# A change to a kernel

A Trainium2 kernel in Tile. Each change is traced through the code before it is run; then its result is given, and at the end why.

## The inputs

From the reference program:

~~~python
D_MODEL = 1024
BATCH = 1
SEQ = 4096
DEPTH = 1
DEC_BATCH = 8
DEC_SEQ = 8
PAST_LEN = 16384
PAGE_SIZE = 128
HEAD_DIM = 64
D_RWKV = D_MODEL // 2
D_ATTN = D_MODEL - D_RWKV
N_RWKV_HEADS = D_RWKV // HEAD_DIM
N_Q_HEADS = D_ATTN // HEAD_DIM
N_KV_HEADS = 2
Q_PER_KV = N_Q_HEADS // N_KV_HEADS
WINDOW = 128
D_DECAY_LORA = 64
D_AAA_LORA = 64
D_PLE = 256
D_SHIFT = 3 * D_RWKV + D_DECAY_LORA + D_AAA_LORA
D_KV = N_KV_HEADS * HEAD_DIM
D_IN = D_SHIFT + D_RWKV + D_ATTN + 2 * D_KV + D_ATTN
NORM_EPS = 1e-6
LNX_EPS = 64e-5
NEG_INF = -1e30
kernel_name = 'hymba_rwkv7_swa_sink_step'
_first_inputs = setup_inputs
_narrow_inputs = setup_inputs
~~~

The reference program's inputs, by name, type and shape:

~~~text
x_prompt: float32 [1, 4096, 1024]
x_sample: float32 [8, 8, 1024]
state_rwkv: float32 [1, 8, 8, 64, 64]
state_shift: float32 [1, 8, 1, 1664]
cache_k: float32 [1, 8, 128, 2, 64]
cache_v: float32 [1, 8, 128, 2, 64]
p_prompt: float32 [1, 1, 4096, 256]
p_sample: float32 [1, 8, 8, 256]
g_norm: float32 [1, 1024]
w_in: float32 [1, 1024, 3456]
mu_shift: float32 [1, 1664]
w0: float32 [1, 512]
w_dec2: float32 [1, 64, 512]
a0: float32 [1, 512]
w_a2: float32 [1, 64, 512]
k_k: float32 [1, 512]
k_a: float32 [1, 512]
r_k: float32 [1, 8, 64]
lnx_w: float32 [1, 512]
lnx_b: float32 [1, 512]
q_norm_w: float32 [1, 64]
k_norm_w: float32 [1, 64]
sinks: float32 [1, 8]
w_out: float32 [1, 1024, 1024]
g_ple: float32 [1, 1024]
w_ple_gate: float32 [1, 1024, 1024]
w_ple_proj: float32 [1, 256, 1024]
~~~

## The kernel

This version passes the check below. Parts that the changes do not touch are left out, as marked.

~~~python
import heapq
from contextlib import ExitStack
import numpy as np
import concourse.bass as bass
import concourse.tile as tile
from concourse import mybir
from concourse.masks import make_identity
from concourse._compat import with_exitstack
F32 = mybir.dt.float32
F32R = mybir.dt.float32r
F16 = mybir.dt.float16
BF16 = mybir.dt.bfloat16
I32 = mybir.dt.int32
U32 = mybir.dt.uint32
# ... lines 15 to 24 left out
GN = 2
AB = 5
SUP = 256
# ... lines 28 to 31 left out
RSQRT_MAGIC = 1597463007.0
V_MU = 0
V_W0 = 13
V_A0 = 17
V_KK = 21
V_KA = 25
V_RK = 29
V_GN = 33
V_GP = 41
# ... lines 41 to 54 stand in the diff
def shape_constants():
    r = np.arange(128)[:, None] % 64
    c = np.arange(64)[None, :]
    f = lambda m: np.broadcast_to(m, (128, m.shape[1])).astype(np.float32)
    cm = np.zeros((128, M_ALL), np.float32)
    def put(col, m):
        cm[:, col:col + m.shape[1]] = f(m)
# ... lines 62 to 70 stand in the diff
    for i, b in enumerate((1, 2, 4, 8, 16, 32)):
        put(M_LEV + 64 * i, f((r // (2 * b) == c // (2 * b)) & (r // b != c // b) & (c < r)) - eye)
    t = np.arange(SUP)[None, :]
    put(M_RST, f(t % CH != 0))
    put(M_RSTS, f(c % 8 != 0))
    put(M_IND, (np.arange(128)[:, None] // 64 == np.arange(2)[None, :]))
    put(M_BROW, f(r // 8 == np.arange(8)[None, :]))
    q = np.arange(128)[:, None]
# ... lines 79 to 81 left out
class Pools:
    def __init__(self, by_tag, other):
        self.by_tag, self.other = by_tag, other
    def tile(self, shape, dt, tag, **kw):
        return self.by_tag.get(tag, self.other).tile(shape, dt, tag=tag, **kw)
# ... lines 87 to 107 left out
def hybrid_step(ctx: ExitStack, tc: tile.TileContext, I, O):
    nc = tc.nc
    T = I["x"].shape[0]
    NSUP = T // SUP
    NT = T // 128
    vec, act, pool, pe, sync = nc.vector, nc.scalar, nc.gpsimd, nc.tensor, nc.sync
    cst = ctx.enter_context(tc.tile_pool(name="cst", bufs=1))
    drp = ctx.enter_context(tc.tile_pool(name="drp", bufs=1, space=DRAM))
    def bc(ap, n):
        return ap.rearrange("p (a o) -> p a o", o=1).to_broadcast([ap.shape[0], ap.shape[1], n])
    def bcm(ap, n):
        return ap.rearrange("p (o a) -> p o a", o=1).to_broadcast([ap.shape[0], n, ap.shape[1]])
# ... lines 120 to 122 left out
    with tc.high_priority(offset=3000):
        sync.dma_start(vecs, I["vecs"])
    def vcol(c):
        return vecs[:, c:c + 1]
    wsl = ctx.enter_context(tc.tile_pool(name="wsl", bufs=1))
# ... lines 128 to 131 left out
    y_d = [drp.tile([SUP, 512], F32, name=f"y_d{j}") for j in range(NSUP)]
    y_d.append(drp.tile([NS, 512], F32, name="y_ds"))
    q_d = [drp.tile([128, NQ], F32, name=f"q_d{i}") for i in range(NT)]
    q_d.append(drp.tile([NS, NQ], F32, name="q_ds"))
    z_d = [drp.tile([128, DM], F32, name=f"z_d{i}") for i in range(NT)]
    z_d.append(drp.tile([NS, DM], F32, name="z_ds"))
    def together(calls, after=()):
        for i, (out, lhs, rhs) in enumerate(calls):
            ins = pe.matmul(out, lhs, rhs, start=True, stop=True)
            follow(ins, i, after)
    def alternate(a, b):
        return [x for pair in zip(a, b) for x in pair]
    def follow(ins, i, after=()):
# ... lines 145 to 150 left out
    def rsqrt_steps(tmp, x, y, scale, floor_, eps, who=""):
        p, n = x.shape[0], x.shape[1]
        xx = tmp.tile([128, 10], F32, tag="rs_x" + who, name="rs_x", bufs=2)[:p, :n]
        xh = tmp.tile([128, 10], F32, tag="rs_h" + who, name="rs_h", bufs=2)[:p, :n]
        t = tmp.tile([128, 10], F32, tag="rs_t" + who, name="rs_t", bufs=2)[:p, :n]
        a = tmp.tile([128, 10], F32, tag="rs_a" + who, name="rs_a", bufs=2)[:p, :n]
# ... lines 157 to 161 left out
        pool.tensor_scalar(xh, xx, -0.5, 0.0, ALU.mult, ALU.add)
        for it in range(3):
            pool.tensor_tensor(t, a, a, ALU.mult)
            pool.tensor_tensor(t, t, xh, ALU.mult)
            pool.tensor_scalar(t, t, 1.0, 1.5, ALU.mult, ALU.add)
            pool.tensor_tensor(y if it == 2 else a, t, a, ALU.mult)
    def rsqrt_column(tmp, x, y, scale, eps):
        p = x.shape[0]
# ... lines 170 to 176 left out
    def col_max(tmp, ps, mx, out):
        m = tmp.tile([128, 1], F32, tag="cm_m", name="cm_m", bufs=1)
        vec.tensor_reduce(m, mx, AX.X, ALU.max, apply_absolute_value=True)
        vec.tensor_scalar(m, m, 1e-30, None, ALU.max)
        ex = tmp.tile([128, 256], F32, tag="nex", name="cm_x", bufs=1)[:, 0:128]
# ... lines 182 to 184 left out
    def weight_scale(tmp, psum, mx, g, ng, col, post):
        if g is not None:
            m3 = mx.rearrange("p (g k) -> p g k", k=KT)
            vec.tensor_tensor(m3, m3, bcm(g, ng), ALU.mult)
        top = tmp.tile([128, 1], F32, tag="sw_t", name="sw_t", bufs=1)
# ... lines 190 to 192 left out
        gs = tmp.tile([128, KT], F32, tag="sw_g", name="sw_g", bufs=2)
# ... lines 194 to 200 left out
    def split(st, gs, hi, lo):
        act.activation(hi, st, AF.Copy, scale=gs)
        vec.scalar_tensor_tensor(lo, st, gs, hi, ALU.mult, ALU.subtract)
    def resident_weights(tmp, psum, W, src, groups, gcol, temp, cols, post):
        parts, S = {}, []
        for i, (a, b) in enumerate(groups):
# ... lines 207 to 210 left out
            def peak(k, d):
                if k == 0:
                    d["mx"] = tmp.tile([128, KT], F32, tag="sw_r", name="sw_r", bufs=4)
# ... lines 214 to 216 left out
            def convert(k, d, i=i, a=a, b=b):
                st, gs = d[k], d["gs"][:, k:k + 1]
                v = W[k][:, a:b].bitcast(F16)
# ... lines 220 to 226 left out
    def streamed_weights(tmp, psum, src, c0, groups, gcol, col, post, after=None):
# ... lines 228 to 237 left out
        def peak(k, g):
            if not d:
                d["mx"] = tmp.tile([128, 2 * KT], F32, tag="sw_m", name="sw_m", bufs=1)
# ... lines 241 to 249 left out
        def convert(k, g):
            a, b = groups[g]
            st = fetch(k, g)
            w = wsl.tile([128, 512], F32, tag="parts", name="parts", bufs=2).bitcast(F16)[:, 0:2 * (b - a)].rearrange(
# ... lines 254 to 256 left out
            if k % 2 == 0:
                wd[k // 2, g] = drp.tile([128, 2, 2, b - a], F16, name=f"wd{col}_{k}{g}")
# ... lines 259 to 263 left out
    def read_weights(wd, kk, g):
        n = wd[kk, g].shape[-1]
        w = ring().rearrange("p k n -> p (k n)").bitcast(F16)[:, 0:4 * n].rearrange("p (k i n) -> p k i n", k=2, i=2)
# ... lines 267 to 270 left out
    def embed_scales(tmp, psum):
        srcs = [(0, I["pT"], k, a, min(a + 512, T)) for k in range(2) for a in range(0, T, 512)]
        srcs += [(0, I["psT"], k, 0, NS) for k in range(2)]
        srcs += [(1, I["w_proj"], k, a, a + 512) for k in range(2) for a in (0, 512)]
        d, L = {}, []
        first = [min(i for i, x in enumerate(srcs) if x[0] == w) for w in range(2)] + [len(srcs)]
        def peak(i, w, src, k, a, b):
            if not d:
                d["mx"] = tmp.tile([128, 2 * KT + 8], F32, tag="sw_p", name="sw_p", bufs=1)
# ... lines 280 to 282 left out
        def scale():
            top = tmp.tile([128, 2], F32, tag="sw_q", name="sw_q", bufs=1)
# ... lines 285 to 290 left out
        for i, x in enumerate(srcs):
# ... lines 292 to 294 left out
    def phase1():
        with ExitStack() as es:
            sp = [es.enter_context(tc.tile_pool(name=f"p1{n}", bufs=2)) for n in "bcde"]
            ck = es.enter_context(tc.tile_pool(name="p1k", bufs=1))
            pg = es.enter_context(tc.tile_pool(name="p1g", bufs=1, space=PSUM))
            pw = es.enter_context(tc.tile_pool(name="p1w", bufs=1, space=PSUM))
            pm = es.enter_context(tc.tile_pool(name="p1m", bufs=2, space=PSUM))
            pi = es.enter_context(tc.tile_pool(name="p1i", bufs=2, space=PSUM))
            pc = es.enter_context(tc.tile_pool(name="p1h", bufs=1, space=PSUM))
            py = es.enter_context(tc.tile_pool(name="p1y", bufs=1, space=PSUM))
            cm = ck.tile([128, M_END], F32, name="cm")
            sync.dma_start(cm, I["masks"][:, 0:M_END])
# ... lines 307 to 322 stand in the diff
            def more_mbd():
                t = [wsl.tile([128, 512], F32, tag="prep", name="mbd", bufs=2).bitcast(F16).rearrange(
                    "p (m t) -> p m t", t=128) for i in range(2)]
# ... lines 326 to 333 stand in the diff
            vec.tensor_scalar(dv[:, 17:21], vecs[:, V_A0:V_A0 + 4], 0.5, None, ALU.mult)
            vec.tensor_scalar(dv[:, 21:25], vecs[:, V_KA:V_KA + 4], 0.5, None, ALU.mult)
# ... lines 336 to 348 stand in the diff
            sync.dma_start(lnb, I["lnx_b"])
            shin = ck.tile([128, NFB, 8], F32, name="shin")
            sync.dma_start(shin, I["shift"])
            carry = ck.tile([128, NFB], F32, name="carry")
            pool.memset(carry, 0.0)
# ... lines 354 to 360 stand in the diff
            for a in range(M_END, M_ALL, 512):
                b = min(a + 512, M_ALL)
                t = sb.tile([128, 512], F32, tag="z", name="mt")
                sync.dma_start(t[:, 0:b - a], I["masks"][:, a:b])
                vec.tensor_copy(cm16[:, a - M_END:b - M_END], t[:, 0:b - a])
            LAST = {}
            D1 = (0, 10, 12, 14)
            def temp1(i, k):
                if i > 1 and k < KT - 1:
                    return None
                if i == 0:
                    tag, bufs = ("AR", AB) if k < AB else ("UV", 3)
                else:
                    tag, bufs = ("TM", "LA")[k // 4] if i == 1 else "Ar", 4
                return sb.tile([128, 512], F32, tag=tag, name="wt", bufs=bufs)
            steps1, W1 = resident_weights(sb, mps, WS, I["w_in"], G1, V_GN, temp1, D1, 1.0 / XS)
            steps2, wdq = streamed_weights(sb, mps, I["w_in"], DSH, G2, V_GN, 2, 1.0 / XS)
            steps3, wdz = streamed_weights(sb, mps, I["w_in"], DSH + NQ, G3, V_GN, 4, 1.0 / XS)
            steps4, wdo = streamed_weights(sb, mps, I["w_out"], 0, G3, None, 6, 0.5, LAST)
            steps5, wdg = streamed_weights(sb, mps, I["w_gate"], 0, G3, V_GP, 8, 1.0 / XS, LAST)
# ... lines 381 to 387 left out
            def group_tile(u, key, shape, bufs):
                g = GD.setdefault(u // GN, {})
                if key not in g:
                    g[key] = sb.tile(shape, F32, tag=key, name=key, bufs=bufs)
# ... lines 392 to 398 left out
            NEXT = dict(zip(ORDER, ORDER[1:]))
# ... lines 400 to 402 left out
            SD = {}
            READM = []
            def info(j):
                smp = j == NSUP
                return smp, (NS if smp else SUP), (1 if smp else 4)
            def x_tok(j, h):
                smp, n, nch = info(j)
                n = NS if smp else 128
                if j == ORDER[0]:
                    xt = sb.tile([128, 256], F32, tag="krv"[h % 3], name="xtok", bufs=3)[:n]
                else:
                    xt = sb.tile([128, 256], F32, tag="xtok", name="xtok", bufs=XT)[:n]
                r0 = 0 if smp else j * SUP + 128 * (h // 4)
                sync.dma_start(xt, I["xs" if smp else "x"][r0:r0 + n, 256 * (h % 4):256 * (h % 4) + 256])
                SD.setdefault(j, {})["x", h] = xt
            def x_feat(j, k):
                smp, n, nch = info(j)
                xf = sb.tile([128, 2, SUP], F32, tag="xf", name="xf", bufs=2)[:, :, :n]
                src = I["xsT"] if smp else I["xT"][:, j * SUP:(j + 1) * SUP]
                sync.dma_start(xf, src[128 * k:128 * k + 256].rearrange("(k p) t -> p k t", p=128))
                SD.setdefault(j, {})["xf", k] = xf
            def x_stats(j):
                L = []
                smp, n, nch = info(j)
                d = SD.setdefault(j, {})
                np_ = NS if smp else 128
                nh = 1 if smp else 2
                ss2 = sb.tile([128, 2, 4], F32, tag="ss2", name="ss2")[:np_, :nh]
                ss = sb.tile([128, 2], F32, tag="ss", name="ss")[:np_, :nh]
                def sq(h):
                    act.activation(d["x", h], d["x", h], AF.Square, accum_out=ss2[:, h // 4, h % 4:h % 4 + 1])
# ... lines 434 to 437 left out
                rs = sb.tile([128, 2], F32, tag="rs", name="rs")[:np_, :nh]
                def rstd():
                    vec.tensor_reduce(ss, ss2, AX.X, ALU.add)
                    rsqrt_steps(sb, ss, rs, 1.0 / DM, None, 1e-6)
                L.append((3.0, rstd))
                def spread():
                    ps = pg.tile([128, SUP], F32, tag="g", name="rb_ps")
                    for h in range(nh):
                        ex = sb.tile([128, 128], F32, tag="rex", name="rex", bufs=1)
                        vec.tensor_copy(ex[:np_], rs[:, h:h + 1].to_broadcast([np_, 128]))
                        pe.transpose(ps[:, h * 128:h * 128 + np_], ex[:np_], ident[:np_, :np_])
                    rb = sb.tile([128, SUP], F32, tag="rb", name="rb", bufs=1)[:, :n]
                    act.activation(rb, ps[:, :n], AF.Copy, scale=XS)
                    d["rb"] = rb
                L.append((1.0, spread))
                return L
            def x_split(j, k):
                smp, n, nch = info(j)
                d = SD[j]
                xf, rb = d["xf", k], d["rb"]
                t, bufs = ("s", 4) if smp else ("", XB)
                xh = sb.tile([128, 2, n], F16, tag="xh" + t, name="xh", bufs=bufs)
                xl = sb.tile([128, 2, n], F16, tag="xl" + t, name="xl", bufs=bufs)
                vec.tensor_tensor(xf, xf, bcm(rb, 2), ALU.mult)
                act.activation(xh, xf, AF.Copy)
                vec.tensor_tensor(xl, xf, xh, ALU.subtract)
                for i in range(2):
                    d["xh", k + i], d["xl", k + i] = xh[:, i], xl[:, i]
                if k + 4 < KT:
                    x_feat(j, k + 4)
            def gemm(j, blk, fin):
                smp, n, nch = info(j)
                st = {}
                def part(k):
                    if k == 0:
                        st["ps"] = pg.tile([128, SUP], F32, tag="g", name="g_ps")[:, :n]
                    xh, xl = SD[j]["xh", k], SD[j]["xl", k]
                    pos = 0 if blk == 12 else 3 * (blk % 4) + (2, 1, 3)[blk // 4]
                    grp = max(pos - 1, 0) // 3
                    wh, wl = W1[k, grp]
                    c = 128 * pos - G1[grp][0]
                    cs = slice(c, c + 128)
                    ps = st["ps"]
                    pe.matmul(ps, wh[:, cs], xh, start=k == 0, stop=False)
                    pe.matmul(ps, wh[:, cs], xl, start=False, stop=False)
                    LAST["g"] = pe.matmul(ps, wl[:, cs], xh, start=False, stop=k == KT - 1)
# ... lines 484 to 489 left out
            def shift(j, blk, ps, out):
                smp, n, nch = info(j)
# ... lines 492 to 494 left out
                act.activation(out, ps, AF.Copy, scale=om)
                if smp:
                    pv = ps.rearrange("p (b t) -> p b t", t=8)
                    ov = out.rearrange("p (b t) -> p b t", t=8)
                    vec.scalar_tensor_tensor(ov[:, :, 1:8], pv[:, :, 0:7], mud, ov[:, :, 1:8], ALU.mult, ALU.add)
                    vec.scalar_tensor_tensor(ov[:, :, 0], shin[:, blk, :], mu, ov[:, :, 0], ALU.mult, ALU.add)
                    act.activation(shin[:, blk, :], pv[:, :, 7], AF.Copy, scale=d1)
                else:
                    vec.scalar_tensor_tensor(out[:, 1:n], ps[:, 0:n - 1], mud, out[:, 1:n], ALU.mult, ALU.add)
                    vec.scalar_tensor_tensor(out[:, 0:1], carry[:, blk:blk + 1], mu, out[:, 0:1], ALU.mult, ALU.add)
                    act.activation(carry[:, blk:blk + 1], ps[:, n - 1:n], AF.Copy, scale=d1)
# ... lines 506 to 519 stand in the diff
                        shift(j, blk, ps, t)
# ... lines 521 to 534 stand in the diff
                    READM.append(act.activation(ta, ps2, AF.Tanh, scale=0.5, bias=dcol(17 + p)))
                    d["L"], d["ta"] = th, ta
                    pool.tensor_scalar(th, th, -0.5 * EXP_M_HALF, -0.5 * EXP_M_HALF, ALU.mult, ALU.add)
                L = gemm(j, 12, lora)
                for p in range(4):
                    L += gemm(j, 4 + p, fin(p, "k", 4 + p))
                    L.append((0.0, lambda p=p: dec(p)))
                    L += gemm(j, p, fin(p, "r", p))
                    last = gemm(j, 8 + p, fin(p, "v", 8 + p))
                    L += last
                return L
            def stage_w(j):
                halves = [(j, 0), (j, 1)] + ([(NSUP, 0)] if j == ORDER[0] else [])
                L = []
                def part(k, i, g, st):
                    jj, h = halves[i]
                    d, m = SD[jj], NS if jj == NSUP else 128
                    if k == 0:
                        st["ps"] = pw.tile([128, 512], F32, tag="w", name="w_ps")[:m, :st["n"]]
                    if i == 0 and k % 2 == 0:
                        st["w", k // 2] = read_weights(wdq if g < 2 else wdz, k // 2, g % 2)
                    xh, xl = d["xh", k][:, 128 * h:128 * h + m], d["xl", k][:, 128 * h:128 * h + m]
# ... lines 557 to 559 left out
                    for x, i in ((xh, 0), (xl, 0), (xh, 1)):
                        for a in range(0, st["n"], c):
                            pe.matmul(st["ps"][:, a:a + c], x, w[:, k % 2, i, a:a + c], start=k == 0 and x is xh and i == 0 and a == 0, stop=k == KT - 1 and i == 1 and a + c == st["n"])
                def fin(i, g, st):
# ... lines 564 to 566 left out
                    if g < 2:
                        act.activation(z, st["ps"], AF.Copy, scale=dsc[:m, 2:3])
                    else:
                        act.activation(z, st["ps"], AF.Tanh, scale=dsc[:m, 5:6])
                        vec.scalar_tensor_tensor(z, z, 1.0, st["ps"], ALU.add, ALU.mult)
                    act.dma_start((q_d if g < 2 else z_d)[i][:, a:b], z)
                for g, (a, b) in enumerate(G2 + G3):
                    st = {"n": b - a}
                    for i, (jj, h) in enumerate(halves):
# ... lines 576 to 585 left out
            def stage_c(u):
                j, p = units[u]
                smp, n, nch = info(j)
                d = UD[u]
                nb = 8 if smp else 4
                sg = n // nb
                hw = NS if smp else 128
                nh = 1 if smp else 2
# ... lines 594 to 596 left out
                def s1():
                    sq = sb.tile([128, SUP], F32, tag="fc", name="sq", bufs=2)[:, :n]
# ... lines 599 to 601 left out
                    vec.tensor_tensor_scan(lw, rsts if smp else rst, lw, 0.0, ALU.mult, ALU.add)
# ... lines 603 to 612 left out
                def s3():
# ... lines 614 to 622 left out
                    f = sb.tile([128, SUP], F32, tag="fc", name="fac", bufs=2)[:, :n]
# ... lines 624 to 627 left out
                def s3a():
                    d["k2"] = sb.tile([128, SUP], F32, tag="k2", name="k2", bufs=1)[:, :n]
                L.append((0.0, s3a))
                L.append((1.0, s3))
                def s4():
                    AR = sb.tile([128, 4, 2, CH], F32, tag="AR", name="AR", bufs=AB)
                    BK = sb.tile([128, 4, 2, CH], F32, tag="BK", name="BK", bufs=3)
                    d["AR"], d["BK"] = AR, BK
                    if smp:
# ... lines 637 to 643 left out
                    for q in range(2):
                        qs = slice(64 * q, 64 * q + 64)
                        d["w_ab"].append(pool.tensor_tensor(bk[1 - q][qs], c_seg(d["k2"])[qs], c_seg(d["L"])[qs], ALU.mult))
                    vec.scalar_tensor_tensor(d["r"], d["r"], vcol(V_RK + p), d["k2"], ALU.mult, ALU.mult)
                L.append((1.0, s4))
                def s5():
                    ex = sb.tile([128, 256], F32, tag="nex", name="nex", bufs=1).rearrange(
# ... lines 651 to 653 left out
                    ps = pm.tile([128, SUP], F32, tag="m", name="nb_ps")
# ... lines 655 to 659 left out
                def s6():
                    vec.tensor_tensor(d["ta"], d["ta"], d["k"], ALU.mult)
                    d["w_ab"].append(vec.tensor_tensor(d["art"], c_seg(d["k"]), d["P"][:, :, 0:sg], ALU.mult))
                    for q in range(2):
                        qs = slice(64 * q, 64 * q + 64)
                        d["w_ab"].append(vec.tensor_tensor(d["bk"][q][qs], c_seg(d["ta"])[qs], c_seg(d["L"])[qs], ALU.mult))
                L.append((1.0, s6))
                def s8():
# ... lines 668 to 670 left out
                    bo = group_tile(u, "bo", [128, GN, nch], 3)
                    for q in range(2):
                        os_ = slice(64 - 64 * q, 128 - 64 * q)
                        for h in range(min(nch, 2)):
                            last = act.activation(bo[os_, h::2], pb[64 * h:64 * h + 64, :nh, q], AF.Copy)
# ... lines 676 to 678 left out
                def s9():
# ... lines 680 to 684 left out
                    if smp:
                        d["s0"] = (UV.rearrange("p c q f -> p (c q f)")[:, 128:512].rearrange("p (b v) -> p b v", v=64),
                                   d["AR"][:, 1])
                        src = I["srwkv"][p].rearrange("p (b v) -> p b v", v=64)
                        sync.dma_start(d["s0"][0], src[:, 0:6])
                        sync.dma_start(d["s0"][1], src[:, 6:8])
                    for q in range(2):
                        os_ = slice(64 - 64 * q, 128 - 64 * q)
                        for r in range(min(nch, 2)):
                            last = act.activation(UV[os_, r:nch:2, q, :],
                                                  ps[64 * r:64 * r + 64, :nh, 64 * q:64 * q + 64], AF.Copy)
# ... lines 696 to 698 left out
            HALF = [slice(0, 64), slice(64, 128)]
            READ = []
            def stage_d(g):
                us = [g * GN + i for i in range(GN)]
                j = units[us[0]][0]
                smp, n, nch = info(j)
                ds = [UD[u] for u in us]
                d = GD[g]
                nb = GN * nch
                L = []
                def a0():
                    for e in ds:
                        e["LA"] = sb.tile([128, 2, 4, 64], F32, tag="LA", name="LA", bufs=4)
                        e["Ar"] = sb.tile([128, 2, 4, 64], F32, tag="Ar", name="Ar", bufs=4)
                    d["Nf"] = nf[1 if smp else 0]
                L.append((0.0, a0))
                def with_states(e):
                    ps = pi.tile([128, 8, 2, 8], F32, tag="i", name="x_ps")
                    AR = e["AR"]
                    for b in range(8):
                        sv = e["s0"][0][:, b] if b < 6 else e["s0"][1][:, b - 6]
                        for qs in HALF:
                            pe.matmul(ps[qs, b], sv[qs], AR[qs, 0, :, 8 * b:8 * b + 8], start=True, stop=True)
                    READ.append(act.activation(AR[:, 2].rearrange("p i (b t) -> p b i t", t=8), ps, AF.Copy))
                if smp:
                    for e in ds:
                        L.append((0.5, lambda e=e: with_states(e)))
                def tmat(i):
                    e = ds[i]
                    pss = [pm.tile([128, 4, 128], F32, tag="m", name="t_ps") for q in range(2)]
# ... lines 729 to 742 stand in the diff
                            act.activation(e["LA"][qs, q], e["AR"][qs, :, 0, :], AF.Copy)
                for i in range(GN):
                    L.append((1.76, lambda i=i: tmat(i)))
                def m0():
                    Nf = d["Nf"][:, :nb]
                    if j == LATER and len(mbd) == 1:
                        more_mbd()
                    M = d["M"] = [x[:, :nb] for x in mbd[g % len(mbd)]]
                    for q, hs in enumerate(HALF):
                        own = slice(64 * q, 64 * q + 64)
                        act.activation(M[0][hs, :, own], Nf[hs], AF.Copy)
                        vec.tensor_tensor(M[1][hs, :, own], Nf[hs], M[0][hs, :, own], ALU.subtract)
                    if len(mbd) > 1:
                        DG = wsl.tile([128, 512], F32, tag="parts", name="DG", bufs=2).bitcast(F16).rearrange(
                            "p (a m t) -> p a m t", a=2, t=64)
                    else:
                        DG = sb.tile([128, 2, GN * 4, 64], F16, tag="DG", name="DG", bufs=2)[:, :, :nb]
                    vec.tensor_tensor(DG[:, 1], Nf, bcm(mg1, nb), ALU.mult)
                    d["DG"] = DG
                L.append((1.2, m0))
                def tmt(e):
                    ps = pm.tile([128, 4, 128], F32, tag="m", name="bk_ps")
                    for c in range(nch):
                        pe.transpose(ps[:, c, :], e["BK"][:, c].rearrange("p a t -> p (a t)"), ident)
                    e["TM"] = sb.tile([128, 4, 2, 64], F32, tag="TM", name="TM", bufs=4)
                    READM.append(act.activation(e["TM"][:, :nch].rearrange("p c q f -> p c (q f)"), ps[:, :nch], AF.Copy))
                for e in ds:
                    L.append((0.45, lambda e=e: tmt(e)))
                def mm(ps, lhs, rhs, fixed=False):
                    return [(ps[hs, m, :], lhs[hs, m, :], rhs[hs] if fixed else rhs[hs, m, :])
                            for m in range(nb) for hs in HALF]
                def mmd(ps, part, rhs):
                    together([(ps[:, m, :], d["M"][part][:, m], rhs(m)) for m in range(nb)])
                def mm2(ps, lhs1, lhs2, rhs, after):
                    i = 0
                    for m in range(nb):
                        for lhs, first in ((lhs1, True), (lhs2, False)):
                            for hs in HALF:
                                follow(pe.matmul(ps[hs, m, :], lhs[hs, m, :], rhs[hs, m, :], start=first, stop=not first),
# ... lines 782 to 785 left out
                def f16t(tag, bufs):
                    return sb.tile([128, GN * 4, 64], F16, tag=tag, name=tag, bufs=bufs)[:, :nb]
                def lev1():
                    ps = psn()
                    mmd(ps, 0, lambda m: eye16)
                    READ.append(vec.tensor_tensor(d["DG"][:, 0], ps, bcm(msk[1], nb), ALU.mult))
                L.append((0.6, lev1))
                def levz(b):
# ... lines 794 to 796 left out
                    READ.append(vec.tensor_tensor(Z, ps, bcm(msk[b], nb), ALU.mult))
                    d["Z"] = Z
                def levd(b):
                    DG, Z = d["DG"], d["Z"]
                    DN = sb.tile([128, 2, GN * 4, 64], F16, tag="DG", name="DG", bufs=2)[:, :, :nb]
                    p0, p1 = psn("dg_ps"), psn("dg_ps")
                    together(alternate(mm(p1, Z, DG[:, 1]), mm(p0, DG[:, 1], Z)), READ[-2:])
                    READ.append(act.activation(DN[:, 0], p0, AF.Copy))
                    READ.append(act.activation(DN[:, 1], p1, AF.Copy))
                    d["DG"] = DN
                levels = (2, 4) if smp else (2, 4, 8, 16, 32)
# ... lines 808 to 811 left out
                def lastd():
# ... lines 813 to 815 left out
                    READ.append(act.activation(d["D6"], ps, AF.Copy))
                L.append((0.6, lastd))
                def nz():
# ... lines 819 to 824 left out
                    READ.append(vec.tensor_tensor(Zf, ps, bcm(mfin, nb), ALU.mult))
                    d["Zf"] = Zf
                L.append((1.2, nz))
                def lastg():
                    ps = psn()
                    together(mm(ps, d["D6"], eye16, fixed=True))
                    d["G6"], d["Zh"], d["Zl"] = f16t("G6", 1), f16t("Z", 3), f16t("Zl", 1)
                    d["w_z"] = [act.activation(d["G6"], ps, AF.Copy)]
                    READ.append(d["w_z"][0])
                    act.activation(d["Zh"], d["Zf"], AF.Copy)
                    d["w_z"].append(vec.tensor_tensor(d["Zl"], d["Zf"], d["Zh"], ALU.subtract))
                L.append((0.6, lastg))
                def ng():
# ... lines 838 to 840 left out
                    READ.append(act.activation(G, ps, AF.Copy))
# ... lines 842 to 844 left out
            def stage_e(g):
                us = [g * GN + i for i in range(GN)]
                j = units[us[0]][0]
                smp, n, nch = info(j)
# ... lines 849 to 852 left out
                nb = GN * nch
                L = []
                UV, G, P = d["UV"], d["G"], d["Pe"]
                def y0():
                    d["yc"] = sb.tile([128, GN * 4, 64], F32, tag="yc", name="yc", bufs=1)[:, :nb]
                    d["y"] = d["yc"].rearrange("p (i c) f -> p i c f", c=nch)
                    d["ybank"] = py.tile([128, 2, 2, GN, 64], F32, tag="y", name="y_ps")
                    for q, hs in enumerate(HALF):
                        if smp:
                            pool.memset(UV[hs, :, 0, q], 0.0)
                        else:
                            d["w_uv"] = [act.activation(UV[hs, :, 0, q], S[sg][hs], AF.Copy)]
# ... lines 865 to 867 left out
                def u0(c):
                    ps = chunk_ps("u0_ps")
                    together([(ps[hs, i], e["LA"][:, q, c], UV[:, i, c, q])
                              for i, e in enumerate(ds) for q, hs in enumerate(HALF)], d["w_uv"])
                    us_ = sb.tile([128, GN, 64], F32, tag="us", name="us", bufs=1)
                    act.activation(us_, ps, AF.Copy)
                    d["us"] = us_
                def u1(c):
                    ps = chunk_ps("u1_ps")
                    d["yps"] = d["ybank"][:, c % 2]
                    together(alternate([(ps[hs, i], G[hs, i * nch + c, :], d["us"][hs, i])
                                        for i in range(GN) for hs in HALF],
                                       [(d["yps"][HALF[1 - q], 0, i], e["AR"][hs, c, 1, :], UV[hs, i, c, q])
                                        for i, e in enumerate(ds) for q, hs in enumerate(HALF)]))
                    for q, hs in enumerate(HALF):
                        d["w_uv"] = [act.activation(UV[hs, :, c, q], ps[hs], AF.Copy)]
                def st_(c):
                    ps = chunk_ps("s_ps")
                    together(alternate([(ps[hs, i], e["TM"][:, c, q], UV[:, i, c, q])
                                        for i, e in enumerate(ds) for q, hs in enumerate(HALF)],
                                       [(d["yps"][HALF[1 - q], 1, i], e["Ar"][:, q, c], UV[:, i, c, q])
                                        for i, e in enumerate(ds) for q in range(2)]), d["w_uv"])
                    t = sb.tile([128, GN, 64], F32, tag="sp", name="sp", bufs=1)
                    vec.tensor_tensor(t, ps, S[sg], ALU.add)
                    if c + 1 < nch:
                        for q, hs in enumerate(HALF):
# ... lines 894 to 900 left out
                def sample(i):
                    e, p = ds[i], pairs[i]
                    LA, Ar, AR, BK, TM = (e[x] for x in ("LA", "Ar", "AR", "BK", "TM"))
# ... lines 904 to 908 left out
                    for q in range(2):
                        qs, X = HALF[q], AR[HALF[q], 2]
# ... lines 911 to 953 left out
                def n2():
# ... lines 955 to 958 left out
                    rs = sb.tile([128, GN * 4], F32, tag="yrs", name="yrs")[:, :nb]
# ... lines 960 to 962 left out
                def n3():
# ... lines 964 to 966 left out
                    for q in range(2):
                        os_ = HALF[1 - q]
# ... lines 969 to 974 left out
                    for i, p in enumerate(pairs):
                        cs, ms = slice(64 * p, 64 * p + 64), slice(i * nch, i * nch + nch)
# ... lines 977 to 1034 left out
            for j in ORDER:
                smp = j == NSUP
# ... lines 1037 to 1071 left out
    def phase_b():
        with ExitStack() as es:
            sp = [es.enter_context(tc.tile_pool(name=f"p2{n}", bufs=2)) for n in "naoh"]
# ... lines 1075 to 1077 left out
            class One:
                def tile(self, shape, dt, name):
                    return sp[0].tile(shape, dt, name=name, bufs=1)
            ck = One()
# ... lines 1082 to 1154 left out
            def stage_n(i):
# ... lines 1156 to 1158 left out
                def ssq():
                    sq = sb.tile([128, 640], F32, tag="sq", name="sq", bufs=1)[:n]
                    act.activation(sq, d["qkv"][:, 0:640], AF.Square)
                    ss = sb.tile([128, 16], F32, tag="ss", name="ss")[:n, :10]
# ... lines 1163 to 1219 left out
                def f():
                    d["qT"] = sb.tile([128, 8, 128], F16, tag="qT", name="qT")
                    sync.dma_start_transpose(out=d["qT"], in_=d["q16"].rearrange("p h a d -> p (h a d)"))
                    d["kT"] = sb.tile([128, 2, 2, 128], F16, tag="kT", name="kT", bufs=3)
                    sync.dma_start_transpose(out=d["kT"].rearrange("p g h t -> p (g h) t"),
                                             in_=d["k16"].rearrange("p g h a d -> p (g h a d)"))
# ... lines 1226 to 1241 left out
                        pp = pq.tile([128, 4, 128], F32, tag="sp", name="sp_ps")
# ... lines 1243 to 1308 left out
            def stage_s():
# ... lines 1310 to 1313 left out
                def kv():
# ... lines 1315 to 1327 left out
                    qs = sb.tile([128, 8, 4, 8], F32, tag="Pc", name="qs")
# ... lines 1329 to 1360 left out
                def pv():
# ... lines 1362 to 1379 left out
                    os_ = wsl.tile([128, 512], F32, tag="prep", name="osm", bufs=2)[:, 0:256].rearrange("p (b t) -> p b t", t=64)
# ... lines 1381 to 1403 left out
            def gemm(get, nk, n, L, fin):
                st = {}
                def part(k):
                    if k == 0:
                        st["ps"] = pg.tile([128, 512], F32, tag="g", name="g_ps")[:n]
                    h, l, wh, wl = get(k)
                    pe.matmul(st["ps"], h, wh, start=k == 0, stop=False)
                    pe.matmul(st["ps"], h, wl, start=False, stop=False)
                def low(k):
                    h, l, wh, wl = get(k)
# ... lines 1414 to 1421 left out
            def stage_o(i):
# ... lines 1423 to 1445 left out
                def fin(c):
                    def f(ps):
                        cs = slice(512 * c, 512 * c + 512)
                        if c == 0:
                            d["h"] = sb.tile([128, DM], F32, tag="h", name="h")[:n]
                        vec.scalar_tensor_tensor(d["h"][:, cs], ps, d["od"], d["x"][:, cs], ALU.mult, ALU.add)
                        if c == 1:
                            ss = sb.tile([128, 2], F32, tag="hs", name="hs")[:n, :1]
                            sq = sb.tile([128, DM], BF16, tag="sh", name="hsq")[:n]
                            act.activation(sq, d["h"], AF.Square, accum_out=ss)
                            rs = sb.tile([128, 2], F32, tag="hr", name="hr")[:n, :1]
                            rsqrt_column(sb, ss, rs, 1.0 / DM / XS / XS, 1e-6 / XS / XS)
                            d["th"], d["tl"] = split(d["h"], rs, n)
                            psplit()
# ... lines 1460 to 1463 left out
            def stage_h(i):
# ... lines 1465 to 1468 left out
                    def f(ps):
                        d["g", c] = sb.tile([128, 512], F32, tag="gt", name="gt")[:n]
                        act.activation(d["g", c], ps, AF.Tanh, scale=dsc[:n, 9:10])
                    return f
                def ple(c):
                    def f(ps):
                        cs = slice(512 * c, 512 * c + 512)
                        t = d["g", c]
                        vec.scalar_tensor_tensor(t, t, 1.0, ps, ALU.add, ALU.mult)
                        vec.scalar_tensor_tensor(t, t, dsc[:n, 18:19], d["h"][:, cs], ALU.mult, ALU.add)
                        dst = O["ys"] if i == NT else O["y"][i * 128:(i + 1) * 128]
                        sync.dma_start(dst[:, cs], t)
# ... lines 1481 to 1503 left out
def build(nc, shapes_in, shapes_out):
    I = {k: nc.dram_tensor(f"in_{k}_dram", s, F32, kind="ExternalInput").ap() for k, s in shapes_in.items()}
# ... lines 1506 to 1571 left out
~~~

## The check

Each version is built for the chip and then run in the instruction-level simulator with its race detector on. The run must end, and the outputs must be finite and agree with the reference within bounds. A version can fail by a data race, a semaphore race, a deadlock, NaN or inf, wrong values, a read of memory that it has not written, or a refusal by the build. The simulator fills memory that was never written with NaN and refuses most reads of bytes that still belong to an earlier tile. Tile gives a tile its slot at its first write; tiles of one tag take their slots in the order in which the code first writes them, while other ready work may be reordered; a deadlock over slots is found when the kernel is built.

## Change 1, to the kernel above

~~~diff
--- before.py
+++ after.py
@@ -41,14 +41,16 @@
 V_QN = 49
 NVEC = 50
 M_LR = 0
-M_LRS = 128
-M_EYE = 256
-M_FIN = 320
-M_G1 = 384
-M_IND = 448
+M_LRS = 64
+M_IND = 128
 M_BROW = M_IND + 2
 M_END = M_BROW + 8
-M_LEV = M_END
+M_LRU = M_END
+M_LRSU = M_LRU + 64
+M_EYE = M_LRSU + 64
+M_FIN = M_EYE + 64
+M_G1 = M_FIN + 64
+M_LEV = M_G1 + 64
 M_RST = M_LEV + 6 * 64
 M_RSTS = M_RST + SUP
 M_ALL = M_RSTS + NS
@@ -62,9 +64,9 @@
     eye = f(r == c)
     seg = f(r // 8 == c // 8)
     put(M_LR, f(r < c))
-    put(M_LR + 64, f(r <= c))
+    put(M_LRU, f(r <= c))
     put(M_LRS, f(r < c) * seg)
-    put(M_LRS + 64, f(r <= c) * seg)
+    put(M_LRSU, f(r <= c) * seg)
     put(M_EYE, eye)
     put(M_FIN, f(c < r) - eye)
     put(M_G1, f((r // 2 == c // 2) & (r < c)) - eye)
@@ -307,16 +309,16 @@
             cm16 = ck.tile([128, M_ALL - M_END], F16, name="cm16")
             def mk(c, w=64):
                 return cm[:, c:c + w]
-            mlr, mlrs = mk(M_LR, 128), mk(M_LRS, 128)
-            eye, mfin, mg1 = mk(M_EYE), mk(M_FIN), mk(M_G1)
             mk16 = lambda c, w: cm16[:, c - M_END:c - M_END + w]
+            mlr, mlrs = (mk(M_LR), mk16(M_LRU, 64)), (mk(M_LRS), mk16(M_LRSU, 64))
+            eye16, mfin, mg1 = mk16(M_EYE, 64), mk16(M_FIN, 64), mk16(M_G1, 64)
             msk = {b: mk16(M_LEV + 64 * i, 64) for i, b in enumerate((1, 2, 4, 8, 16, 32))}
             rst, rsts = mk16(M_RST, SUP), mk16(M_RSTS, NS)
             ind2, brow = mk(M_IND, 2), mk(M_BROW, 8)
             nf = [ck.tile([128, GN * (4 if i == 0 else 1), 64], F32, name=f"nf{i}") for i in range(2)]
             for t in nf:
                 pool.memset(t, 0.0)
-                vec.tensor_tensor(t, t, bcm(eye, t.shape[1]), ALU.subtract)
+                vec.tensor_tensor(t, t, bcm(eye16, t.shape[1]), ALU.subtract)
             mb0 = ck.tile([128, 2, GN * 4, 128], F16, name="mbd")
             pool.memset(mb0, 0.0)
             mbd = [[mb0[:, i] for i in range(2)]]
@@ -326,8 +328,6 @@
                 for x in t:
                     pool.memset(x, 0.0)
                 mbd.append(t)
-            eye16 = ck.tile([128, 64], F16, name="eye16")
-            vec.tensor_copy(eye16, eye)
             dv = ck.tile([128, 42], F32, name="dv")
             vec.tensor_scalar(dv[:, 0:13], vecs[:, V_MU:V_MU + 13], -1.0, 1.0, ALU.mult, ALU.add)
             vec.tensor_scalar(dv[:, 13:17], vecs[:, V_W0:V_W0 + 4], 0.5, None, ALU.mult)
@@ -336,13 +336,14 @@
             vec.tensor_scalar(dv[:, 25:29], vecs[:, V_KA:V_KA + 4], -0.5, 1.0, ALU.mult, ALU.add)
             def dcol(c):
                 return dv[:, c:c + 1]
-            wlh = ck.tile([128, 512], F32R, name="wlh")
-            wll = ck.tile([128, 512], F32R, name="wll")
-            wl = sp[0].tile([128, 512], F32, tag="z", name="wl")
-            sync.dma_start(wl[0:64], I["w_dec2"])
-            sync.dma_start(wl[64:128], I["w_a2"])
-            act.activation(wlh, wl, AF.Copy)
-            vec.tensor_tensor(wll, wl, wlh.bitcast(F32), ALU.subtract)
+            wlr = []
+            for x in ("w_dec2", "w_a2"):
+                w2 = ck.tile([128, 512], F32R, name=x)
+                wl = sp[0].tile([128, 512], F32, tag="z", name="wl")
+                sync.dma_start(wl[0:64], I[x])
+                act.activation(w2[0:64], wl[0:64], AF.Copy)
+                vec.tensor_tensor(w2[64:128], wl[0:64], w2[0:64].bitcast(F32), ALU.subtract)
+                wlr.append(w2)
             lnw = ck.tile([128, 256], F32, name="lnw")
             sync.dma_start(lnw, I["lnx_w"])
             lnb = ck.tile([128, 256], F32, name="lnb")
@@ -354,7 +355,7 @@
             G1 = [(0, 512), (512, 896), (896, 1280), (1280, DSH)]
             G2 = [(0, 384), (384, NQ)]
             mps = lambda: pm.tile([128, 128], F32, tag="m", name="cm_ps")
-            tags = [("z sw_m sw_t sw_g sw_r sw_p sw_q cm_m rex xtok xf ss2 ss rs rb xh xl xhs xls rs_x rs_h rs_t rs_a lor t1 t2", sp[0]),
+            tags = [("z sw_m sw_t sw_g sw_r sw_p sw_q cm_m rex xtok xf ss2 ss rs rb xh xl xhs xls rs_x rs_h rs_t rs_a t10 t11 t20 t21", sp[0]),
                     ("k r v L ta fc nk rs_xc rs_hc rs_tc rs_ac k2 P nex", sp[1]),
                     ("BK DG Z D6 Zf G6 Zl", sp[2])]
             sb = Pools({t: p for names, p in tags for t in names.split()}, sp[3])
@@ -506,14 +507,19 @@
             def stage_b(j):
                 smp, n, nch = info(j)
                 def lora(ps):
-                    lr = sb.tile([128, SUP], F32, tag="lor", name="lor", bufs=1)[:, :n]
+                    lr = sb.tile([128, SUP], F32, tag="nex", name="lor", bufs=1)[:, :n]
                     shift(j, 12, ps, lr)
                     act.activation(lr[0:64], lr[0:64], AF.Tanh)
-                    t1 = sb.tile([128, SUP], F32R, tag="t1", name="t1", bufs=1)[:, :n]
-                    t2 = sb.tile([128, SUP], F32R, tag="t2", name="t2", bufs=1)[:, :n]
-                    act.activation(t1, lr, AF.Copy)
-                    vec.tensor_tensor(t2, lr, t1.bitcast(F32), ALU.subtract)
-                    SD[j]["lor"] = t1, t2
+                    SD[j]["lor"] = []
+                    for i, hs in enumerate((slice(0, 64), slice(64, 128))):
+                        t1 = sb.tile([128, SUP], F32R, tag=f"t1{i}", name="t1", bufs=1)[:, :n]
+                        t2 = sb.tile([128, SUP], F32R, tag=f"t2{i}", name="t2", bufs=1)[:, :n]
+                        os_ = slice(64 - 64 * i, 128 - 64 * i)
+                        act.activation(t1[hs], lr[hs], AF.Copy)
+                        act.activation(t1[os_], lr[hs], AF.Copy)
+                        vec.tensor_tensor(t2[hs], lr[hs], t1[hs].bitcast(F32), ALU.subtract)
+                        vec.tensor_tensor(t2[os_], lr[hs], t1[hs].bitcast(F32), ALU.subtract)
+                        SD[j]["lor"].append((t1, t2))
                 def fin(p, key, blk):
                     def f(ps):
                         t = sb.tile([128, SUP], F32, tag=key, name=key, bufs=3)[:, :n]
@@ -521,14 +527,13 @@
                         UD.setdefault(4 * j + p, {})[key] = t
                     return f
                 def dec(p):
-                    t1, t2 = SD[j]["lor"]
                     d = UD[4 * j + p]
                     ps = pm.tile([128, SUP], F32, tag="m", name="d_ps")[:, :n]
                     ps2 = pm.tile([128, SUP], F32, tag="m", name="a_ps")[:, :n]
                     cs = slice(p * 128, p * 128 + 128)
-                    for i, (w, t) in enumerate(((wlh, t1), (wlh, t2), (wll, t1))):
-                        for o, hs in ((ps, slice(0, 64)), (ps2, slice(64, 128))):
-                            pe.matmul(o, w[hs, cs], t[hs], start=i == 0, stop=i == 2)
+                    for o, w, ts in zip((ps, ps2), wlr, SD[j]["lor"]):
+                        for i, t in enumerate(ts):
+                            pe.matmul(o, w[:, cs], t, start=i == 0, stop=i == 1)
                     th = sb.tile([128, SUP], F32, tag="L", name="L")[:, :n]
                     READM.append(act.activation(th, ps, AF.Tanh, scale=0.5, bias=dcol(13 + p)))
                     ta = sb.tile([128, SUP], F32, tag="ta", name="ta")[:, :n]
@@ -729,14 +734,14 @@
                     together([(pss[q][:, c, :], e["BK"][qs, c].rearrange("p a t -> p (a t)"),
                                e["AR"][qs, c].rearrange("p a t -> p (a t)"))
                               for c in range(nch) for q, qs in enumerate(HALF)], e["w_ab"] + READM[-2:])
-                    mk_ = mlrs if smp else mlr
+                    mk0, mk1 = mlrs if smp else mlr
                     for q, qs in enumerate(HALF):
                         os_, ps = HALF[1 - q], pss[q]
-                        vec.copy_predicated(d["Nf"][qs, i * nch:(i + 1) * nch], bcm(mk_[qs, 0:64].bitcast(U32), nch),
+                        vec.copy_predicated(d["Nf"][qs, i * nch:(i + 1) * nch], bcm(mk0[qs].bitcast(U32), nch),
                                             ps[qs, :nch, 0:64])
-                        vec.tensor_tensor(e["LA"][os_, q, :nch], ps[os_, :nch, 0:64], bcm(mk_[os_, 0:64], nch), ALU.mult)
+                        vec.tensor_tensor(e["LA"][os_, q, :nch], ps[os_, :nch, 0:64], bcm(mk0[os_], nch), ALU.mult)
                         READM.append(vec.tensor_tensor(e["Ar"][:, q, :nch], ps[:, :nch, 64:128],
-                                                      bcm(mk_[:, 64:128], nch), ALU.mult))
+                                                      bcm(mk1, nch), ALU.mult))
                         if smp:
                             pool.memset(e["LA"][qs, q, :nch], 0.0)
                         else:
~~~

### Trace

1. The diff in order.
 - Constants: `M_LR`, `M_LRS`, `M_IND` and `M_BROW` stay below `M_END`. `M_LRU`, `M_LRSU`, `M_EYE`, `M_FIN` and `M_G1` move above it.
 - `shape_constants`: two `put` columns are renamed.
 - Mask views in `phase1`: `mlr`/`mlrs` become pairs; `eye16`, `mfin` and `mg1` become F16 views of `cm16`; the `nf` subtraction takes `eye16`.
 - The separate `eye16` tile and its copy from `eye` are removed.
 - `wlh`/`wll` become two F32R tiles in `wlr`, hi in partitions 0-63 and lo in 64-127.
 - Tag list: `lor t1 t2` out, `t10 t11 t20 t21` in.
 - `lora`: `lor` uses tag `nex`, and four tiles replace two.
 - `dec`: two K=128 matmuls per output replace three K=64 ones.
 - `tmat`: masks come from the pair.

2. Column arithmetic. New: `M_LR` 0, `M_LRS` 64, `M_IND` 128, `M_BROW` 130, `M_END` 138. Then `M_LRU` 138, `M_LRSU` 202, `M_EYE` 266, `M_FIN` 330, `M_G1` 394, `M_LEV` 458, `M_RST` 842, `M_RSTS` 1098, and with `NS` = 64, `M_ALL` 1162. Old: `M_END` was 448+2+8 = 458, and `M_LEV` was 458 as well, so `M_ALL` was also 1162. No two `put` ranges overlap. The width of `I["masks"]` is unchanged.

3. Loading of `cm16`. The loop `for a in range(M_END, M_ALL, 512)` now runs a = 138 (b = 650) and a = 650 (b = 1162). Each trip loads a `z` tile and copies 512 columns into `cm16[:, a - M_END:b - M_END]`, that is 0:512 and 512:1024. `cm16` has 1024 columns, so the whole tile is covered and nothing is out of bounds. All the masks hold -1, 0 or 1, exact in F16.

4. Who writes the moved masks before their first read? `eye16 = mk16(M_EYE, 64)` is `cm16[:, 128:192]`. Its first reader is in the `nf` loop: `vec.tensor_tensor(t, t, bcm(eye16, t.shape[1]), ALU.subtract)`, at lines 319-321. The only printed writer of `cm16` is `vec.tensor_copy(cm16[:, a - M_END:b - M_END], t[:, 0:b - a])`, in the loop after `sb = Pools(...)`, some forty lines later. Could an earlier write exist between? The lines from `cm16 = ck.tile(...)` to the `nf` loop all stand in the diff: they hold the `mk` and `mk16` views, `nf` allocation, `pool.memset(t, 0.0)`, and nothing that writes `cm16`. The one DMA above fills `cm`, columns 0:138, which is another tile.

5. Could the scheduler put the copy ahead of the subtraction? Tile derives its dependencies from accesses in the order the code makes them. With the read of `cm16` coming first, the later copy is a write after that read, so the copy must wait for the read. The order that would repair the data is the one the dependency forbids. Previously the subtraction read `eye`, a view of `cm`, whose DMA stood above it; that ordering went away with the change.

6. First trip: i = 0, `nf0` is [128, 8, 64]; the memset gives 0, then 0 minus `cm16` bytes never written. `cm16` has no earlier write, hence also no slot obtained before this read. Second trip: i = 1, `nf1` is [128, 2, 64], same read. In the simulator the bytes would be NaN fill if the memory is fresh, or would belong to something else. Either way the read is of memory this tile never wrote, on every schedule.

7. Would the values matter? `tmat` only overwrites `Nf` under the mask r < c by `copy_predicated`; the diagonal and lower part keep what the subtraction left. So a bad `nf` would flow through `m0` into `M` and `DG` for every group. This is downstream of the read.

8. Other readers of the moved masks. `mfin`, `mg1`, the `msk` views and `mk1` are used inside `stage_d` closures, which are built long after the `cm16` loop. `eye16` in `lev1` and `lastg` likewise. `rst` and `rsts` were always in `cm16`. The `nf` loop is the only printed reader ahead of the copy.

9. `tmat` masks. `mk0[qs]` is F32 in `cm`, so `.bitcast(U32)` keeps its 64 columns; `mk1` is F16 [128, 64] against F32 PSUM and an F32 output. One PSUM input each, and the VectorE rule in the Trainium skill's PSUM page allows one. These are legal.

10. `wlr`. Trip one: `wl[0:64]` gets `w_dec2`, `act.activation(w2[0:64], wl[0:64], AF.Copy)` rounds to hi, then `w2[64:128]` takes wl minus hi. Both SBUF inputs start at partition 0, the output at 64. All 128 partitions of `w2` are written before `dec`. `wl[64:128]` is never written and never read. The second trip takes the other `z` buffer or waits for it.

11. `lora`. i = 0: `hs` 0:64, `os_` 64:128; i = 1: `hs` 64:128, `os_` 0:64. Both halves of `t1` and `t2` are written. Inputs of each subtraction start at the same partition (0 and 0, or 64 and 64), so the two-quadrant condition of the Vector engine page is not met. Sum in `dec`: [hi; lo]·[t1; t1] + [hi; lo]·[t2; t2] = hi·t1 + lo·t1 + hi·t2 + lo·t2, the former three terms plus a small one. `start=i == 0`, `stop=i == 1`; `ps` and `ps2` are separate PSUM tiles, so neither start clears the other's bits.

12. Tag `nex` with `bufs=1`: `lor` is [128, 256] F32, the shape of the others under that tag, and is last read inside `lora`. It holds no reader past that call, so no slot cycle is visible. Space: `cm` loses 320·4 = 1280 B, `cm16` gains 640, the old `eye16` frees 128, and `t*` tiles go from 3072 (with `lor`) to 4096, +1024. The net is +256 B; the total cannot be formed.

13. Weighing. The arithmetic of the LoRA part and of the masks holds up. One fault is certain on any schedule: the `nf` subtraction reads `cm16` columns 128:192 before anything has written them. The expected first failure is a read of never-written memory; NaN in an output, or an error over the unplaced tile at build, would be another face of the same read.

Verdict before the run: it reads memory that it has not written, or goes out of bounds (chance of passing: 3 in 100).

### Result

The version read memory that it had not written, or went out of bounds.

~~~text
RuntimeError: Attempt to read data for sbuf tensor cm16_197 (id: 18) accessed memory that's uninitialized
~~~

## Trying a fix

Steps 4 to 6 found this fault: `cm16_197` in the message is the tile `cm16`, read through `eye16` as columns 128:192 by the `nf` subtraction before its loading loop. The repair moves that subtraction below the loop, keeping the identity in F16; the memsets stay.

~~~diff
--- before.py
+++ after.py
@@ -319,5 +319,4 @@
             for t in nf:
                 pool.memset(t, 0.0)
-                vec.tensor_tensor(t, t, bcm(eye16, t.shape[1]), ALU.subtract)
             mb0 = ck.tile([128, 2, GN * 4, 128], F16, name="mbd")
             pool.memset(mb0, 0.0)
@@ -365,4 +364,6 @@
                 sync.dma_start(t[:, 0:b - a], I["masks"][:, a:b])
                 vec.tensor_copy(cm16[:, a - M_END:b - M_END], t[:, 0:b - a])
+            for t in nf:
+                vec.tensor_tensor(t, t, bcm(eye16, t.shape[1]), ALU.subtract)
             LAST = {}
             D1 = (0, 10, 12, 14)
~~~

Both trips of the loop, covering columns 0:1024, now precede the read, so Tile makes the subtraction wait for the copy that wrote columns 128:192. No tile is added, and the failing version was already built and placed, so space and slots should hold. What remains is a fault hidden behind the early stop, most likely a semaphore race around the reshaped matmuls in `dec` or the shared tag `nex`. That risk is moderate; the values look right. Chance of passing: 77 in 100.

The patched version passed the check.

The run confirms that the patched version builds and agrees with the reference; it was not run on a chip. The patch cures the fault: the subtraction now takes its mask from columns already written. Only the `nf` subtraction moves below the `cm16` loop; its memsets stay above it, and no part of the change is given up. No other printed reader of `cm16` stands before that loop. The feared race in `dec` or clash over `nex` did not show.

## Why change 1 failed

The deciding rule is that Tile takes its dependencies from the accesses in code order. A read traced first makes the later copy wait for it, so no reordering can supply the mask in time.

In the starting kernel the same subtraction took `eye`, a view of `cm`, and `sync.dma_start(cm, I["masks"][:, 0:M_END])` stood above it; that order protected it.

On a chip, by the code and not run, `nf` would hold zero minus leftover SBUF contents, and `copy_predicated` in `tmat` replaces only the entries under its mask.

The trace in hindsight. The forecast before the first run was right, and by the real cause. Steps 4 and 5 decided it, and both hold. The recounts hold too: `M_END` 138, two trips of 512 columns filling all 1024, and a net growth of 256 bytes. Steps 6 and 13 left open how the fault would show; the build went through, and the simulator stopped at the read. Steps 9 to 12 named no second fault, and the patched version passes with those `lora`, `dec` and `tmat` lines unchanged. Step 12 could not form the space total, because pool lines are left out; the build of both versions settles that doubt.

To carry over. When a change moves a constant from one tile to another, find the code that writes the constant's bytes in the new tile and check that every reader of those bytes, set-up code included, stands after it in code order.
